# A change to a kernel

A Trainium2 kernel in raw Bass. Each change is traced through the code before it is run; then its result is given, and at the end why.

## The inputs

From the reference program:

~~~python
D_MODEL = 1024
BATCH = 1
SEQ = 1024
DEPTH = 1
DEC_BATCH = 8
DEC_SEQ = 1
PAST_LEN = 1024
PAGE_SIZE = 128
HEAD_DIM = 64
W_MIX = D_MODEL
W_SB = W_MIX // 2
W_FOX = W_MIX - W_SB
H_SB = W_SB // HEAD_DIM
H_FOX = W_FOX // HEAD_DIM
N_HEADS = H_SB + H_FOX
D_FF = 4 * D_MODEL
N_META = 16
Q_BLOCK = 128
N_IN = 3 * W_SB + 3 * W_FOX + H_FOX
EPS = 1e-6
NEG = -1e30
FORGET_BIAS_INIT = 2.0
kernel_name = "hymba_stickbreaking_fox_decode_step"
_drawn_inputs = setup_inputs
def setup_inputs(seed: int = 0) -> dict:
    key = jax.random.key(seed)
    ks = jax.random.split(key, 24)
    n_pages = PAST_LEN // PAGE_SIZE
    n_used = DEC_BATCH * n_pages
    n_pool = n_used + (n_used + 3) // 4
    nrm = lambda k, shape, s=1.0: jax.random.normal(k, shape, jnp.float32) * s
    gain = lambda k, shape: 1.0 + nrm(k, shape, 0.05)
    page_table = jax.random.permutation(ks[5], n_pool)[:n_used].reshape(DEC_BATCH, n_pages).astype(jnp.int32)
    return {
        "x_prompt": nrm(ks[0], (BATCH, SEQ, D_MODEL)),
        "x_sample": nrm(ks[1], (DEC_BATCH, DEC_SEQ, D_MODEL)),
        "cache_k": nrm(ks[2], (DEPTH, n_pool, PAGE_SIZE, N_HEADS, HEAD_DIM)),
        "cache_v": nrm(ks[3], (DEPTH, n_pool, PAGE_SIZE, N_HEADS, HEAD_DIM)),
        "cache_logf": jax.nn.log_sigmoid(FORGET_BIAS_INIT + nrm(ks[4], (DEPTH, n_pool, PAGE_SIZE, H_FOX))),
        "page_table": page_table,
        "meta_tokens": nrm(ks[6], (N_META, D_MODEL)),
        "norm_attn": gain(ks[7], (DEPTH, D_MODEL)),
        "w_in": nrm(ks[8], (DEPTH, D_MODEL, N_IN), D_MODEL ** -0.5),
        "b_forget": FORGET_BIAS_INIT + nrm(ks[9], (DEPTH, H_FOX), 0.5),
        "q_norm": gain(ks[10], (DEPTH, HEAD_DIM)),
        "k_norm": gain(ks[11], (DEPTH, HEAD_DIM)),
        "out_norm_sb": gain(ks[12], (DEPTH, W_SB)),
        "out_norm_fox": gain(ks[13], (DEPTH, W_FOX)),
        "w_out": nrm(ks[14], (DEPTH, W_MIX, D_MODEL), W_MIX ** -0.5),
        "norm_mlp": gain(ks[15], (DEPTH, D_MODEL)),
        "w_up": nrm(ks[16], (DEPTH, D_MODEL, D_FF), D_MODEL ** -0.5),
        "w_down": nrm(ks[17], (DEPTH, D_FF, D_MODEL), D_FF ** -0.5),
    }
def setup_inputs(seed=0):
    import zlib
    import numpy as np
    out = dict(_drawn_inputs(seed))
    spreads = {}
    factors = {}
    for name, (base, spread) in spreads.items():
        noise = np.random.default_rng([zlib.crc32(name.encode()), seed]).standard_normal(out[name].shape)
        drawn = base * np.exp(spread * noise) if base else spread * noise
        out[name] = __import__('jax').numpy.asarray(drawn.astype(out[name].dtype))
    for name, factor in factors.items():
        out[name] = (out[name] * factor).astype(out[name].dtype)
    return out
~~~

## The kernel

This version passes the check below. Parts that the changes do not touch are left out, as marked.

~~~python
from contextlib import ExitStack
import concourse.bass as bass
import concourse.mybir as mybir
from concourse.alu_op_type import AluOpType as ALU
F32 = mybir.dt.float32
F32R = mybir.dt.float32r
BF16 = mybir.dt.bfloat16
I32 = mybir.dt.int32
ACT = mybir.ActivationFunctionType
AX = mybir.AxisListType
P = 128
D = 1024
KT = D // P
META, SEQ = 16, 1024
TP = META + SEQ
NB = 8
T = TP + NB
HD = 64
H_SB = H_FOX = 8
NH = H_SB + H_FOX
PAIRS = NH // 2
PAGES = 8
EPS = 1e-6
SCALE = HD ** -0.5
NEG = -1e30
FF = 4 * D
BIG = float(2.0 ** 60)
TW = 1152
NBLK = TW // P
CH = [(0, 350), (350, 700), (700, T)]
QC = [(0, 350), (350, 700), (700, TP)]
UNITS = []
# ... lines 33 to 37 left out
NU = len(UNITS)
# ... lines 39 to 45 left out
def last_of_chunk(u):
    return UNITS[u][1] == 0
# ... lines 48 to 52 left out
def finished_before(u):
    return 2 * UNITS[u][0]
class Arena:
    def __init__(self, tensor, size):
        self.t, self.size, self.at = tensor, size, 0
    def take(self, *shape, part=P):
        n = 1
        for s in shape:
            n *= s
        assert self.at + n <= self.size, (self.at, n, self.size)
        ap = self.t[0:part, self.at:self.at + n]
        self.at += n
        if len(shape) == 2:
            ap = ap.rearrange("p (a b) -> p a b", a=shape[0])
        if len(shape) == 3:
            ap = ap.rearrange("p (a b c) -> p a b c", a=shape[0], b=shape[1])
        return ap
    def back(self, at=0):
        self.at = at
def f(ap):
    return ap.bitcast(F32)
def hymba_kernel(nc, x_prompt, x_sample, cache_k, cache_v, cache_logf, page_table, meta_tokens, norm_attn,
                 w_in, b_forget, q_norm, k_norm, out_norm_sb, out_norm_fox, w_out, norm_mlp, w_up, w_down,
                 y_prompt, y_sample, nk_prompt, nv_prompt, nl_prompt, nk_sample, nv_sample, nl_sample):
    ctx = ExitStack()
    with ctx:
# ... lines 79 to 84 stand in the diff
        ps = ctx.enter_context(nc.psum_tensor("ps", [P, 8, 512], F32))
        psf = ps[:, :, :].rearrange("p b n -> p (b n)")
        cf, cr, cb = arena(ctx, "const_f32", 688), arena(ctx, "const_f32r", 384, F32R), arena(
# ... lines 88 to 104 left out
                def _(sp):
                    for s in used:
                        sp.sem_clear(s)
# ... lines 108 to 111 left out
        with ExitStack() as keep:
# ... lines 113 to 120 left out
            with ExitStack() as st:
                fa, ra = arena(st, "gate_f32", 5000), arena(st, "gate_f32r", 2048, F32R)
# ... lines 123 to 135 stand in the diff
            hT = [ha.take(KT, T), ha.take(KT, T)]
            xa = arena(keep, "x_f32", KT * T)
# ... lines 138 to 161 left out
        block = st.enter_context(nc.Block())
# ... lines 163 to 171 left out
        def _(pool):
            for ap, start, _, _, _, _ in jobs:
                pool.memset(ap, start).then_inc(filled, 1)
            pool.wait_ge(filled, len(jobs))
            for ap, _, cm, step, op, fill in jobs:
                pool.affine_select(out=ap, in_=ap, compare_op=op, fill=fill, base=0, pattern=[[step, P]],
                                   channel_multiplier=cm).then_inc(built, 1)
        @block.scalar
        def _(act):
            act.preload_act_table_set("natural_log_exp_and_others")
# ... lines 182 to 200 left out
        last = pe.matmul(out, wlo[:, k, :], h[0][:, k, t0:t1], start=False, stop=(k == kt - 1))
    return last
def load_and_transpose(nc, fa, ps, c, xT, x_prompt, x_sample, meta_tokens, xT_d):
    nat = fa.take(4, D)
    xp = x_prompt[0]
    with ExitStack() as st:
        sem = lambda n: c["sems"](nc.semaphore(n))
        rows = [sem(f"rows{i}") for i in range(4)]
        turned, moved_a, moved_v, kept = sem("turned"), sem("moved_a"), sem("moved_v"), sem("kept")
        block = st.enter_context(nc.Block())
# ... lines 211 to 250 left out
        def _(act):
            moves(act, 0, moved_a, lambda o, i: act.activation(o, i, ACT.Copy))
        @block.vector
        def _(dve):
            moves(dve, 1, moved_v, dve.tensor_copy)
def rms(nc, tag, fa, ps, c, xT, groups, hT):
    at = fa.at
    sq, acc = fa.take(2, T), fa.take(T)
    gain = c["gain"]
    G = len(groups)
    with ExitStack() as st:
        sem = lambda n: c["sems"](nc.semaphore(f"{tag}_{n}"))
        gains, squared, added, summed, root, scaled, hi_done, lo_done = (sem(n) for n in (
            "gains", "squared", "added", "summed", "root", "scaled", "hi", "lo"))
        block = st.enter_context(nc.Block())
        @block.sync
        def _(sp):
            with nc.allow_non_contiguous_dma("gain columns"):
                for a, b, g in groups:
                    sp.dma_start(gain[:, a:b], g.rearrange("(k p) -> p k", p=P)).then_inc(gains, 16)
# ... lines 271 to 291 left out
        def _(pe):
            n = 0
            for gi, (a, b, _) in enumerate(groups):
                n += b - a
                pe.wait_ge(added, n)
                for ci, (t0, t1) in enumerate(CH):
                    if gi:
                        pe.wait_ge(root, 4 * gi)
                    pe.matmul(ps[:, ci, 0:t1 - t0], c["ones"], acc[:, t0:t1], start=True,
                              stop=True).then_inc(summed, 1)
# ... lines 302 to 330 left out
def forget_gates(nc, fa, ra, ps, c, hT, w_in, b_forget, nl_prompt, nl_sample):
    raw = fa.take(KT, P)
    whi, wlo = ra.take(KT, P), ra.take(KT, P)
    fb, e, lf = (fa.take(TW)[0:H_FOX, :] for _ in range(3))
    carry, lfn, nck = fa.take(H_FOX), c["lfn"], c["nck"]
    NF = H_FOX
    with ExitStack() as st:
        sem = lambda n: c["sems"](nc.semaphore(f"fg_{n}"))
        zeroed, loaded, whi_s, wlo_s, proj, biased, expd, capped, logd, gate, turned, nat, sums, stored, scan = (
            sem(n) for n in ("zeroed", "loaded", "whi", "wlo", "proj", "biased", "expd", "capped", "logd",
                             "gate", "turned", "nat", "sums", "stored", "scan"))
        block = st.enter_context(nc.Block())
# ... lines 343 to 356 left out
        def _(act):
            act.wait_ge(loaded, 32)
            act.activation(whi, raw, ACT.Copy).then_inc(whi_s, 1)
            for ci, (t0, t1) in enumerate(CH):
                act.wait_ge(proj, ci + 1)
                act.activation(fb[:, t0:t1], ps[0:NF, ci, 0:t1 - t0], ACT.Identity,
                               bias=c["bf"]).then_inc(biased, 1)
            act.wait_ge(biased, 3)
            act.activation(e[:, 0:T], fb[:, 0:T], ACT.Exp, scale=-1.0).then_inc(expd, 1)
            act.wait_ge(capped, 1)
            act.activation(e[:, 0:T], e[:, 0:T], ACT.Ln, bias=c["one"][0:NF, :]).then_inc(logd, 1)
# ... lines 368 to 387 left out
        def _(dve):
# ... lines 389 to 403 left out
            dve.scalar_tensor_tensor(nck, lfn.rearrange("p j h -> p h j"), -1.0, strict, ALU.mult,
                                     ALU.add).then_inc(scan, 1)
            n = 2
            for j in range(NBLK):
                dve.wait_ge(scan, n)
                dve.tensor_tensor(nck[:, :, j], nck[:, :, j], carry, ALU.subtract).then_inc(scan, 1)
# ... lines 410 to 445 stand in the diff
        nmh, nml = fa.take(NBLK).bitcast(BF16), fa.take(NBLK).bitcast(BF16)
        zc, ee, sph, spl = None, None, None, None
# ... lines 448 to 450 left out
    with ExitStack() as st:
        sem = lambda n: c["sems"](nc.semaphore(f"{tag}_{n}"))
        w_loaded = [sem("w_loaded0"), sem("w_loaded1")]
        w_hi, w_lo, proj, evac = sem("w_hi"), sem("w_lo"), sem("proj"), sem("evac")
        split_hi, split_lo, dup = sem("split_hi"), sem("split_lo"), sem("dup")
        k_turned, v_turned, k_nat, v_nat, v_hi, v_lo, stored, o_stored = (sem(n) for n in (
            "k_turned", "v_turned", "k_nat", "v_nat", "v_hi", "v_lo", "stored", "o_stored"))
        fin_moved, fin = sem("fin_moved"), sem("fin")
        pair_free, v_free = sem("pair_free"), sem("v_free")
# ... lines 460 to 467 stand in the diff
            e_done, z_kept, e_cap, l_done, sp_done, sph_done, spl_done, tri, x_done = (sem(n) for n in (
                "e_done", "z_kept", "e_cap", "l_done", "sp_done", "sph_done", "spl_done", "tri", "x_done"))
        block = st.enter_context(nc.Block())
        @block.sync
        def _(sp):
            if fox:
                with nc.allow_non_contiguous_dma("gain columns"):
                    for g, src in ((c["qg"], q_norm), (c["kg"], k_norm)):
# ... lines 476 to 481 stand in the diff
                for t in range(3):
                    if t == 2:
# ... lines 484 to 499 left out
                for nat, done, per, prompt, sample in ((kn, k_nat, 3, nk_prompt, nk_sample),
                                                       (vn, v_nat, 3, nv_prompt, nv_sample)):
                    sp.wait_ge(done, it * per + per)
                    rows = prompt[0, 0].rearrange("t h d -> t (h d)")[:, col]
                    sp.dma_start(rows[0:D, :].rearrange("(j p) n -> p j n", p=P), nat[:, 0:8, :]
                                 ).then_inc(stored, 16)
                    sp.dma_start(rows[D:TP, :], nat[0:META, 8, :]).then_inc(stored, 16)
                    sp.dma_start(sample[0, :, 0].rearrange("b h d -> b (h d)")[:, col],
# ... lines 508 to 517 stand in the diff
        @block.scalar
        def _(act):
            with act.Fori(0, N_IT) as it:
# ... lines 521 to 526 left out
                def take(t):
                    if t == 2:
                        act.wait_ge(v_free, it + 1)
                    for ci, (t0, t1) in enumerate(CH):
                        act.wait_ge(proj, it * 9 + 3 * t + ci + 1)
                        act.activation(dst[t][:, t0:t1], ps[:, ci, 0:t1 - t0], ACT.Copy,
                                       scale=SCALE if (t == 0 and not fox) else 1.0).then_inc(evac, 1)
# ... lines 534 to 572 left out
                for g in range(3):
# ... lines 574 to 579 left out
                    act.activation(vs[:, 4 * g:4 * g + w, :, 0:HD],
                                   vn[:, 4 * g:4 * g + w, :].rearrange("p j (h d) -> p j h d", h=2),
                                   ACT.Copy).then_inc(v_hi, 1)
                def finish(u):
                    act.wait_ge(pv_done, it * NU + u + 1)
                    cc, _, h, _, _, _ = UNITS[u]
                    n = finished_before(u) + h
                    if n:
# ... lines 588 to 599 stand in the diff
                    for h in range(2):
# ... lines 601 to 617 stand in the diff
                            _, _, _, q0, q1, _ = UNITS[s]
                            n = q1 - q0
# ... lines 620 to 622 left out
                            act.activation(ee[:, s % 4, 0:n], zc[:, s % 6, 0:n], ACT.Exp).then_inc(e_done, 1)
# ... lines 624 to 644 left out
        def _(dve):
# ... lines 646 to 650 left out
            with dve.Fori(0, N_IT) as it:
# ... lines 652 to 678 left out
                for g in range(3):
                    w = 4 if g < 2 else 1
                    dve.wait_ge(v_hi, it * 3 + g + 1)
                    dve.tensor_tensor(vs[:, 4 * g:4 * g + w, :, HD:P],
                                      vn[:, 4 * g:4 * g + w, :].rearrange("p j (h d) -> p j h d", h=2),
                                      f(vs[:, 4 * g:4 * g + w, :, 0:HD]), ALU.subtract).then_inc(v_lo, 1)
# ... lines 685 to 695 stand in the diff
                    n = finished_before(u) + h
                    q0, q1 = QC[cc]
                    o = vT[h * HD:(h + 1) * HD, q0:q1]
                    dve.wait_ge(fin_moved, it * 6 + n + 1)
                    if not fox:
                        dve.tensor_tensor(o, ps[0:HD, 5 + h, 0:q1 - q0], low_rows[0:HD, 0:q1 - q0], ALU.add
                                          ).then_inc(fin, 1)
# ... lines 703 to 710 stand in the diff
                        h, i = divmod(n, 9)
                        m = min(P, TP - i * P)
# ... lines 713 to 724 stand in the diff
                    dve.scalar_tensor_tensor(nml[:, 0:18], mx.rearrange("p h j -> p (h j)"), -1.0,
                                             nmh[:, 0:18], ALU.mult, ALU.subtract).then_inc(nm_l, 1)
                    for h in range(2):
# ... lines 728 to 739 stand in the diff
                            n = UNITS[s][4] - UNITS[s][3]
                            dve.wait_ge(z_done, it * NU + s + 1)
                            if s >= 6:
                                dve.wait_ge(pl_done, it * NU + s - 5)
# ... lines 744 to 767 left out
        if not fox:
            @block.gpsimd
            def _(pool):
                with pool.Fori(0, N_IT) as it:
                    for u in range(NU):
                        n = UNITS[u][4] - UNITS[u][3]
# ... lines 774 to 779 stand in the diff
                for t in range(3):
                    pe.wait_ge(w_lo, it * 3 + t + 1)
# ... lines 782 to 801 left out
                for g in range(3):
# ... lines 803 to 805 left out
                    last.then_inc(v_turned, 1)
                pe.wait_ge(k_nat, it * 3 + 3)
                pe.wait_ge(v_nat, it * 3 + 3)
                pe.wait_ge(v_lo, it * 3 + 3)
# ... lines 810 to 816 stand in the diff
                        off = q0 - j * P
                        pe.matmul(z[:, 0:mask], c["identb"],
# ... lines 819 to 824 left out
                    last.then_inc(z_done, 1)
                def values(u):
                    cc, j, h, q0, q1, _ = UNITS[u]
# ... lines 828 to 844 stand in the diff
                    cc, _, h, q0, q1, _ = UNITS[u]
                    n, off = q1 - q0, q0 - QC[cc][0]
                    first = which == "ntri" and first_of_chunk(u)
# ... lines 848 to 853 left out
                    pe.matmul(ps[:, 3 + h, off:off + n], c[which], sph[:, u % 5, 0:n], start=first, stop=False,
                              skip_group_check=True)
                    pe.matmul(ps[:, 3 + h, off:off + n], c[which], spl[:, u % 5, 0:n], start=False, stop=True,
                              skip_group_check=True).then_inc(tri, 1)
# ... lines 858 to 870 stand in the diff
                            w = i * P + m
# ... lines 872 to 879 stand in the diff
                                pe.matmul(psf[:, base + k0:base + k1], q, kb[h * HD:(h + 1) * HD, k0:k1],
                                          start=True, stop=True)
                            last = pe.matmul(psf[:, base + i * P:base + w], c["identb"],
# ... lines 883 to 886 left out
                    for h in range(2):
                        for j in range(NBLK):
# ... lines 889 to 891 left out
                            last = pe.matmul(o, nml[:, h * 9 + j:h * 9 + j + 1].broadcast_to([P, P]),
                                             c["identb"], start=False, stop=True, skip_group_check=True)
# ... lines 894 to 906 stand in the diff
                        if s < NU:
                            if s >= 3:
# ... lines 909 to 911 left out
                            sums(s - 5, "nrest")
                        if 3 <= s <= NU + 2:
# ... lines 914 to 925 stand in the diff
    z_ = fa.take(NB, PAGES, H_SB)
    later, laterf = fa.take(NB, PAGES, H_SB), fa.take(NB, PAGES, H_FOX)
    t_ = fa.take(NB, PAGES, H_FOX)
    rowb = fa.take(2, NB, H_FOX)
    mx, m_all, es, rs, den = (fa.take(NBH) for _ in range(5))
    mxc = fa.take(1)
    qn, kn, own = fa.take(D // 2)[0:NB, :], fa.take(D // 2)[0:NB, :], fa.take(H_FOX)[0:NB, :]
    vn = fa.take(D // 2)[0:NB, :]
    pt = fa.take(NBP)[0:1, :].bitcast(I32)
# ... lines 935 to 939 left out
    SS = S[:, :, :, 0:H_SB]
    rows = lambda ap: ap[0].rearrange("r h d -> r (h d)")
# ... lines 942 to 1000 stand in the diff
        act_d, dve_d, pe_d, pool_d, load_d, v_used, own_d, own_in, pt2 = (sem(n) for n in (
            "act", "dve", "pe", "pool", "load", "v_used", "own", "own_in", "pt2"))
        block = st.enter_context(nc.Block())
        @block.sync
        def _(sp):
            sp.dma_start(qn, qn_d[:, D // 2:D]).then_inc(load_d, 16)
            sp.dma_start(kn, nk_sample[0, :, 0].rearrange("b h d -> b (h d)")[:, D // 2:D]).then_inc(load_d, 16)
            sp.dma_start(vn, nv_sample[0, :, 0].rearrange("b h d -> b (h d)")[:, D // 2:D]).then_inc(load_d, 16)
            sp.dma_start(rowb[:, 0], nl_sample[0, :, 0, :].partition_broadcast(P)).then_inc(load_d, 16)
            sp.wait_ge(own_d, 2)
            sp.dma_start(row_d[:, 0:H_FOX], own).then_inc(own_in, 16)
            sp.wait_ge(own_in, 16)
            sp.dma_start(rowb[:, 1], row_d[:, 0:H_FOX].partition_broadcast(P)).then_inc(own_in, 16)
# ... lines 1014 to 1128 left out
        def _(dve):
            dve_program(dve, False)
        @block.gpsimd
        def _(pool):
            pool.memset(dmask, 1.0).then_inc(pool_d, 1)
            pool.memset(qsel, 0.0).then_inc(pool_d, 1)
            pool.wait_ge(pool_d, 2)
            for cc in range(4):
                part = dmask[32 * cc:32 * cc + 32]
                pool.affine_select(out=part, in_=part, compare_op=ALU.is_equal, fill=0.0, base=0,
                                   pattern=[[-1, NH], [0, HD]], channel_multiplier=1).then_inc(pool_d, 1)
                pool.memset(qsel[32 * cc:32 * cc + 32, cc:cc + 1], 1.0).then_inc(pool_d, 1)
# ... lines 1141 to 1183 left out
    done = c["sems"](nc.semaphore("reloaded"))
    with nc.Block() as block:
        @block.sync
        def _(sp):
            sp.dma_start(oT[:, :, 0:TP], oT_d.rearrange("k p t -> p k t")).then_inc(done, 16)
            sp.dma_start(xT, xT_d.rearrange("k p t -> p k t")).then_inc(done, 16)
            sp.wait_ge(done, 32)
        @block.vector
        def _(dve):
            dve.tensor_copy(oT[:, :, TP:T], c["o_sample"])
def out_projection(nc, fa, ra, ps, c, hT, xT, w_out):
    raw, whi, wlo = fa.take(4, KT, P), ra.take(2, KT, P), ra.take(2, KT, P)
    N = KT // 4
    with ExitStack() as st:
        sem = lambda n: c["sems"](nc.semaphore(f"wo_{n}"))
        loaded = [sem(f"loaded{i}") for i in range(4)]
        w_hi, w_lo, proj, added = sem("hi"), sem("lo"), sem("proj"), sem("added")
        block = st.enter_context(nc.Block())
        @block.sync
        def _(sp):
            for t in range(KT):
                if t >= 4:
                    sp.wait_ge(w_lo, t - 3)
                sp.dma_start(raw[:, t % 4], w_out[0][:, t * P:(t + 1) * P].rearrange("(k p) n -> p k n", p=P)
                             ).then_inc(loaded[t % 4], 16)
        @block.scalar
        def _(act):
            for t in range(KT):
                act.wait_ge(loaded[t % 4], 16 * (t // 4 + 1))
                if t >= 2:
                    act.wait_ge(proj, 3 * (t - 1))
                act.activation(whi[:, t % 2], raw[:, t % 4], ACT.Copy).then_inc(w_hi, 1)
# ... lines 1216 to 1230 left out
        def _(pe):
            for t in range(KT):
                pe.wait_ge(w_lo, t + 1)
                for ci, (t0, t1) in enumerate(CH):
                    if t >= 2:
                        pe.wait_ge(added, 3 * (t - 2) + ci + 1)
                    product(pe, ps[:, 3 * (t % 2) + ci, 0:t1 - t0], whi[:, t % 2], wlo[:, t % 2], hT, t0, t1, KT
                            ).then_inc(proj, 1)
def mlp(nc, fa, ra, ps, c, hT, xT, w_up, w_down):
    G = 4
    JOBS = 2 * G
    N_GROUPS = FF // (G * P)
    raw, whi, wlo = fa.take(4, KT * P), ra.take(4, KT * P), ra.take(4, KT * P)
# ... lines 1244 to 1250 left out
        sem = lambda n: c["sems"](nc.semaphore(f"mlp_{n}"))
        loaded = [sem(f"loaded{i}") for i in range(4)]
        w_hi, w_lo, done = sem("w_hi"), sem("w_lo"), sem("done")
        relu_d, sq_d, u_hi, u_lo, down_added = (sem(n) for n in ("relu", "sq", "u_hi", "u_lo", "down_added"))
        block = st.enter_context(nc.Block())
# ... lines 1256 to 1360 left out
    nat = fa.take(4, D)
    with ExitStack() as st:
        sem = lambda n: c["sems"](nc.semaphore(f"y_{n}"))
        stored = [sem(f"stored{i}") for i in range(4)]
        turned, moved_a, moved_v = sem("turned"), sem("moved_a"), sem("moved_v")
        block = st.enter_context(nc.Block())
# ... lines 1367 to 1384 left out
        def _(pe):
            for i in range(NBLK):
                m = min(P, T - i * P)
                for g in range(2):
                    if i >= 2:
                        pe.wait_ge(moved_v if g else moved_a, i - 1)
                    for k in range(4):
                        last = pe.transpose(ps[0:m, 2 * (i % 2) + g, k * P:(k + 1) * P],
                                            xT[:, 4 * g + k, i * P:i * P + m], c["ident"])
                    last.then_inc(turned, 1)
# ... lines 1395 to 1402 left out
        def _(act):
            moves(act, 0, moved_a, lambda o, i: act.activation(o, i, ACT.Copy))
        @block.vector
        def _(dve):
            moves(dve, 1, moved_v, dve.tensor_copy)
# ... lines 1408 to 1423 left out
    for i, shape in enumerate(_OUTS):
# ... lines 1425 to 1428 left out
~~~

## The check

Each version is built for the chip and then run in the instruction-level simulator with its race detector on. The run must end, and the outputs must be finite and agree with the reference within bounds. A version can fail by a data race, a semaphore race, a deadlock, NaN or inf, wrong values, a read of memory that it has not written, or a refusal by the build. The simulator fills memory that was never written with NaN and refuses most reads of bytes that still belong to an earlier tile.

## Change 1, to the kernel above

~~~diff
--- before.py
+++ after.py
@@ -79,6 +79,7 @@
         xT_d = nc.dram_tensor("xT_scratch", [KT, P, T], F32).ap()
         oT_d = nc.dram_tensor("oT_scratch", [KT, P, TP], F32).ap()
         qn_d = nc.dram_tensor("q_sample_scratch", [NB, NH * HD], F32).ap()
+        s_d = nc.dram_tensor("sample_scores_scratch", [PAIRS // 2, P, NB * PAGES * 4], F32).ap()
         row_d = nc.dram_tensor("row_scratch", [NB, 2 * H_FOX], F32).ap()
         def arena(stack, name, size, dtype=F32):
             return Arena(stack.enter_context(nc.sbuf_tensor(name, [P, size], dtype)), size)
@@ -123,13 +124,13 @@
                 forget_gates(nc, fa, ra, ps, c, hT, w_in, b_forget, nl_prompt, nl_sample)
             clear_semaphores()
             with ExitStack() as st:
-                fa, ra = arena(st, "pair_f32", 14100), arena(st, "pair_f32r", 20808, F32R)
+                fa, ra = arena(st, "pair_f32", 7704), arena(st, "pair_f32r", 15208, F32R)
                 head_pairs(nc, fa, ra, ps, psf, c, hT, w_in, q_norm, k_norm, nk_prompt, nv_prompt, nk_sample,
-                           nv_sample, qn_d, oT_d)
+                           nv_sample, qn_d, oT_d, s_d, cache_k, page_table)
         clear_semaphores()
         with ExitStack() as st:
             fa = arena(st, "decode_f32", 50000)
-            decode(nc, fa, ps, psf, c, cache_k, cache_v, cache_logf, page_table, qn_d, row_d, nk_sample,
+            decode(nc, fa, ps, psf, c, cache_k, cache_v, cache_logf, page_table, qn_d, row_d, s_d, nk_sample,
                    nv_sample, nl_sample)
         with ExitStack() as keep:
             ha = arena(keep, "h_normed2", 2 * KT * T, F32R)
@@ -410,36 +411,47 @@
                 dve.tensor_tensor(carry, carry, ps[:, 5, j * NF:(j + 1) * NF], ALU.add).then_inc(scan, 1)
                 n += 2
 def head_pairs(nc, fa, ra, ps, psf, c, hT, w_in, q_norm, k_norm, nk_prompt, nv_prompt, nk_sample, nv_sample,
-               qn_d, oT_d):
+               qn_d, oT_d, s_d, cache_k, page_table):
+    nat = fa.take(2, TW)
+    kn, vn = (nat[:, g].rearrange("p (a n) -> p a n", n=P) for g in range(2))
     b = dict(
-        qT=fa.take(T), kT=fa.take(TW), vT=fa.take(TW), raw=fa.take(2, KT, P), kn=fa.take(NBLK, P),
-        vn=fa.take(NBLK, P),
+        qT=fa.take(T), kT=fa.take(TW), vT=fa.take(TW), raw=fa.take(2, KT, P), nat=nat, kn=kn, vn=vn,
         qh=ra.take(2, T), ql=ra.take(2, T), ks=ra.take(2, TW), vs=ra.take(NBLK, 2, P),
-        whi=ra.take(2, KT, P), wlo=ra.take(2, KT, P), hi=ra.take(TW), lo=ra.take(TW),
-        ph=ra.take(3, 350), pl=ra.take(3, 350))
+        whi=ra.take(2, KT, P), wlo=ra.take(2, KT, P), hi=ra.take(TW), lo=ra.take(TW))
     with nc.Block() as block:
         @block.vector
         def _(dve):
             dve.memset(b["kT"], 0.0)
             dve.memset(b["vT"], 0.0)
-    f1, r1 = fa.at, ra.at
     for fox in range(2):
-        fa.back(f1)
-        ra.back(r1)
-        pair_loop(nc, fox, fa, ra, ps, psf, c, b, hT, w_in, q_norm, k_norm, nk_prompt, nv_prompt, nk_sample,
-                  nv_sample, qn_d, oT_d)
+        with ExitStack() as st:
+            size_f, size_r = (8472, 2800) if fox else (3500, 5600)
+            fa = Arena(st.enter_context(nc.sbuf_tensor(f"heads{fox}_f32", [P, size_f], F32)), size_f)
+            ra = Arena(st.enter_context(nc.sbuf_tensor(f"heads{fox}_f32r", [P, size_r], F32R)), size_r)
+            pair_loop(nc, fox, fa, ra, ps, psf, c, b, hT, w_in, q_norm, k_norm, nk_prompt, nv_prompt,
+                      nk_sample, nv_sample, qn_d, oT_d, s_d, cache_k, page_table)
 def pair_loop(nc, fox, fa, ra, ps, psf, c, b, hT, w_in, q_norm, k_norm, nk_prompt, nv_prompt, nk_sample,
-              nv_sample, qn_d, oT_d):
-    qT, kT, vT, raw, kn, vn, qh, ql, ks, vs, whi, wlo, hi, lo, ph, pl = (b[n] for n in (
-        "qT", "kT", "vT", "raw", "kn", "vn", "qh", "ql", "ks", "vs", "whi", "wlo", "hi", "lo", "ph", "pl"))
+              nv_sample, qn_d, oT_d, s_d, cache_k, page_table):
+    qT, kT, vT, raw, kn, vn, qh, ql, ks, vs, whi, wlo, hi, lo = (b[n] for n in (
+        "qT", "kT", "vT", "raw", "kn", "vn", "qh", "ql", "ks", "vs", "whi", "wlo", "hi", "lo"))
     dst = [qT, kT, vT]
     low_rows = qT
     N_IT = PAIRS // 2
+    FL = 4
+    RP = 4 if fox else 3
+    ph, pl = ra.take(RP, 350), ra.take(RP, 350)
+    Z = [0, 1, 2, 7] if fox else [0, 1, 2]
+    NZ = len(Z)
     if fox:
         rs = fa.take(T)
-        prob = fa.take(3, 350)
+        prob = fa.take(5, 350)
+        dec_s = fa.take(2 * NB, 16)
+        dec_q = b["nat"][:, :, 0:NB * P].rearrange("p g (b n) -> p g b n", b=NB)
+        dec_k = [raw[:, i].rearrange("p k n -> p (k n)").rearrange("p (q g n) -> p q g n", q=PAGES // 2, g=2)
+                 for i in range(2)]
+        pt = fa.take(NB * PAGES)[0:1, :].bitcast(I32)
         half = lambda: fa.take(T // 2).bitcast(BF16)
-        nckb = fa.take(TP)
+        nckb = [fa.take(TP), fa.take(TP)]
         mrh, mrl = [half(), half()], [half(), half()]
         qb, kb, junk = fa.take(TW // 2).bitcast(BF16), half(), rs.bitcast(BF16)
         nckp, mx = fa.take(2, NBLK), fa.take(2, NBLK)
@@ -460,8 +472,11 @@
         z_done, p_done, ph_done, pl_done, pv_done = (sem(n) for n in (
             "z_done", "p_done", "ph_done", "pl_done", "pv_done"))
         if fox:
-            g_loaded, squared, ssum, root, normed, fin_part = (sem(n) for n in (
-                "g_loaded", "squared", "ssum", "root", "normed", "fin_part"))
+            g_loaded, squared, ssum, root, normed, fin_part, den_log, den_inv = (sem(n) for n in (
+                "g_loaded", "squared", "ssum", "root", "normed", "fin_part", "den_log", "den_inv"))
+            pt_in, dq_in, dk_in, dk_mult, dk_free, ds_stored, dstep, carry = (sem(n) for n in (
+                "pt_in", "dq_in", "dk_in", "dk_mult", "dk_free", "ds_stored", "dstep", "carry"))
+            dk_in = [dk_in, sem("dk_in1")]
             qkb, nck_ps, nck_sb, s_done, mxd, nm_h, nm_l, mr_ps, mr_h, mr_l, setup, stepped = (sem(n) for n in (
                 "qkb", "nck_ps", "nck_sb", "s_done", "mxd", "nm_h", "nm_l", "mr_ps", "mr_h", "mr_l", "setup", "stepped"))
         else:
@@ -476,6 +491,8 @@
                         for h in range(2):
                             sp.dma_start(g[h * HD:(h + 1) * HD, :], src[0].rearrange("(d a) -> d a", a=1)
                                          ).then_inc(g_loaded, 16)
+                sp.dma_start(pt, page_table.rearrange("(a b) n -> a (b n)", a=1)).then_inc(pt_in, 16)
+                sp.wait_ge(pt_in, 16)
             sp.sem_inc(pair_free, 1)
             sp.sem_inc(v_free, 1)
             with sp.Fori(0, N_IT) as it:
@@ -508,10 +525,35 @@
                                  nat[META:META + NB, 8, :]).then_inc(stored, 16)
                 with nc.allow_non_contiguous_dma("eight columns"):
                     sp.dma_start(qn_d[:, col].rearrange("b n -> n b"), qT[:, TP:T]).then_inc(stored, 16)
+                if fox:
+                    sp.wait_ge(v_lo, it * 3 + 3)
+                    sp.wait_ge(stored, it * 112 + 112)
+                    sp.sem_inc(carry, 1)
+                    for g in range(2):
+                        sp.dma_start(dec_q[:, g], qn_d[:, bass.ds(it * P + g * 512, P)].partition_broadcast(P)
+                                     ).then_inc(dq_in, 16)
+                    with sp.Fori(0, NB) as b_:
+                        for p in range(PAGES):
+                            page = sp.value_load(pt[0:1, bass.ds(b_ * PAGES + p, 1)], min_val=0,
+                                                 max_val=cache_k.shape[1] - 1)
+                            half_, slot = p // (PAGES // 2), p % (PAGES // 2)
+                            if slot == 0:
+                                sp.wait_ge(dk_free, it * (2 * NB) + b_ * 2 + half_ + 1)
+                                sp.sem_inc(carry, 1)
+                            src = cache_k[0, bass.ds(page, 1)].rearrange("a r h d -> r (a h d)").rearrange(
+                                "r (g n) -> r g n", g=2)[:, :, bass.ds(it * P, P)]
+                            sp.dma_start(dec_k[half_][:, slot], src).then_inc(dk_in[half_], 16)
+                    sp.wait_ge(dk_free, it * (2 * NB) + 2 * NB + 2)
+                    sp.sem_inc(carry, 1)
+                    sp.dma_start(s_d[bass.ds(it, 1)].rearrange("a p n -> p (a n)"),
+                                 dec_s.rearrange("p b n -> p (b n)")).then_inc(ds_stored, 16)
                 sp.wait_ge(fin, it * 6 + 6)
                 sp.dma_start(oT_d[bass.ds(it + fox * N_IT, 1)].rearrange("a p t -> p (a t)"), vT[:, 0:TP]
                              ).then_inc(o_stored, 16)
-                sp.wait_ge(stored, it * 112 + 112)
+                if fox:
+                    sp.wait_ge(ds_stored, it * 16 + 16)
+                else:
+                    sp.wait_ge(stored, it * 112 + 112)
                 sp.sem_inc(pair_free, 1)
                 sp.wait_ge(o_stored, it * 16 + 16)
                 sp.sem_inc(v_free, 1)
@@ -588,12 +630,16 @@
                         act.wait_ge(fin, it * 6 + n)
                     w = QC[cc][1] - QC[cc][0]
                     act.activation(low_rows[0:HD, 0:w], ps[HD:P, 5 + h, 0:w], ACT.Copy).then_inc(fin_moved, 1)
+                    if fox:
+                        inv = low_rows[0:HD, 400:400 + w]
+                        act.activation(inv, ps[0:HD, 3 + h, 0:w], ACT.Ln).then_inc(den_log, 1)
+                        act.wait_ge(den_log, it * 6 + finished_before(u) + h + 1)
+                        act.activation(inv, inv, ACT.Exp, scale=-1.0).then_inc(den_inv, 1)
                 if fox:
                     for h in range(2):
+                        base = 5 * 512 * (1 - h)
                         act.wait_ge(nck_ps, it * 2 + h + 1)
-                        if h:
-                            act.wait_ge(mxd, it * 18 + 9)
-                        act.activation(nckb, psf[:, 5 * 512:5 * 512 + TP], ACT.Copy).then_inc(nck_sb, 1)
+                        act.activation(nckb[h], psf[:, base:base + TP], ACT.Copy).then_inc(nck_sb, 1)
                     act.wait_ge(mxd, it * 18 + 18)
                     act.activation(nmh[:, 0:18], mx.rearrange("p h j -> p (h j)"), ACT.Copy,
                                    scale=-1.0).then_inc(nm_h, 1)
@@ -601,17 +647,17 @@
                         act.wait_ge(mr_ps, it * 2 + h + 1)
                         act.activation(mrh[h][:, 0:TP], psf[:, 5 * 512 * h:5 * 512 * h + TP],
                                        ACT.Copy).then_inc(mr_h, 1)
-                    for s in range(NU + 3):
+                    for s in range(NU + FL):
                         if s < NU:
                             cc, j, h, q0, q1, _ = UNITS[s]
                             n = q1 - q0
                             act.wait_ge(z_done, it * NU + s + 1)
-                            if s >= 3:
-                                act.wait_ge(pl_done, it * NU + s - 2)
-                            act.activation(prob[:, s % 3, 0:n], ps[:, s % 3, 0:n], ACT.Exp,
+                            if s >= 5:
+                                act.wait_ge(pl_done, it * NU + s - 4)
+                            act.activation(prob[:, s % 5, 0:n], ps[:, Z[s % NZ], 0:n], ACT.Exp,
                                            bias=nckp[:, h, j:j + 1]).then_inc(p_done, 1)
-                        if s >= 3 and last_of_chunk(s - 3):
-                            finish(s - 3)
+                        if s >= FL and last_of_chunk(s - FL):
+                            finish(s - FL)
                 else:
                     for s in range(NU + 7):
                         if s < NU:
@@ -685,11 +731,11 @@
                 def split_p(u, src):
                     n = UNITS[u][4] - UNITS[u][3]
                     dve.wait_ge(p_done, it * NU + u + 1)
-                    if u >= 3:
-                        dve.wait_ge(pv_done, it * NU + u - 2)
-                    dve.tensor_copy(ph[:, u % 3, 0:n], src).then_inc(ph_done, 1)
+                    if u >= RP:
+                        dve.wait_ge(pv_done, it * NU + u - RP + 1)
+                    dve.tensor_copy(ph[:, u % RP, 0:n], src).then_inc(ph_done, 1)
                     dve.wait_ge(ph_done, it * NU + u + 1)
-                    dve.tensor_tensor(pl[:, u % 3, 0:n], src, f(ph[:, u % 3, 0:n]), ALU.subtract
+                    dve.tensor_tensor(pl[:, u % RP, 0:n], src, f(ph[:, u % RP, 0:n]), ALU.subtract
                                       ).then_inc(pl_done, 1)
                 def finish(u):
                     cc, _, h, _, _, _ = UNITS[u]
@@ -703,8 +749,8 @@
                     else:
                         t0, t1 = low_rows[0:HD, 0:q1 - q0], low_rows[0:HD, 400:400 + q1 - q0]
                         dve.tensor_tensor(t0, ps[0:HD, 5 + h, 0:q1 - q0], t0, ALU.add).then_inc(fin_part, 1)
-                        dve.reciprocal(t1, ps[0:HD, 3 + h, 0:q1 - q0]).then_inc(fin_part, 1)
-                        dve.wait_ge(fin_part, it * 12 + 2 * n + 2)
+                        dve.wait_ge(den_inv, it * 6 + n + 1)
+                        dve.wait_ge(fin_part, it * 6 + n + 1)
                         dve.tensor_tensor(o, t0, t1, ALU.mult).then_inc(fin, 1)
                 if fox:
                     for n in range(18):
@@ -713,12 +759,13 @@
                         w = i * P + m
                         base = 5 * 512 * (n % 2)
                         dve.wait_ge(s_done, it * 18 + n + 1)
-                        dve.wait_ge(nck_sb, it * 2 + h + 1)
+                        if n < 2:
+                            dve.wait_ge(nck_sb, it * 2 + 2)
                         if n:
                             dve.wait_ge(mxd, it * 18 + n)
                         dve.sem_inc(stepped, 1)
                         dve.tensor_tensor_reduce(out=junk[:, 0:w], in0=psf[:, base:base + w],
-                                                 in1=nckb[:, 0:w], scale=1.0, scalar=NEG, op0=ALU.add,
+                                                 in1=nckb[h][:, 0:w], scale=1.0, scalar=NEG, op0=ALU.add,
                                                  op1=ALU.max, accum_out=mx[:, h, i:i + 1]).then_inc(mxd, 1)
                     dve.wait_ge(nm_h, it + 1)
                     dve.wait_ge(mxd, it * 18 + 18)
@@ -728,12 +775,11 @@
                         dve.wait_ge(mr_h, it * 2 + h + 1)
                         dve.tensor_tensor(mrl[h][:, 0:TP], psf[:, 5 * 512 * h:5 * 512 * h + TP],
                                           mrh[h][:, 0:TP], ALU.subtract).then_inc(mr_l, 1)
-                    for s in range(NU + 3):
-                        if 1 <= s <= NU:
-                            u = s - 1
-                            split_p(u, prob[:, u % 3, 0:UNITS[u][4] - UNITS[u][3]])
-                        if s >= 3 and last_of_chunk(s - 3):
-                            finish(s - 3)
+                    for u in range(NU + FL):
+                        if u < NU:
+                            split_p(u, prob[:, u % 5, 0:UNITS[u][4] - UNITS[u][3]])
+                        if u >= FL and last_of_chunk(u - FL):
+                            finish(u - FL)
                 else:
                     for s in range(NU + 7):
                         if s < NU:
@@ -774,6 +820,34 @@
                         pool.wait_ge(sph_done, it * NU + u + 1)
                         pool.tensor_tensor(spl[:, u % 5, 0:n], ee[:, u % 4, 0:n], f(sph[:, u % 5, 0:n]),
                                            ALU.subtract).then_inc(spl_done, 1)
+        else:
+            @block.gpsimd
+            def _(pool):
+                pool.sem_inc(dk_free, 2)
+                with pool.Fori(0, N_IT) as it:
+                    pool.wait_ge(dq_in, it * 32 + 32)
+                    pool.wait_ge(pair_free, it + 1)
+                    pool.sem_inc(dstep, 1)
+                    with pool.Fori(0, NB) as b_:
+                        for half_ in range(2):
+                            k = dec_k[half_]
+                            pool.wait_ge(dk_in[half_], it * (64 * NB) + b_ * 64 + 64)
+                            pool.sem_inc(dstep, 1)
+                            q = dec_q[:, :, bass.ds(b_, 1), :].rearrange("p g a n -> p a g n")
+                            pool.tensor_tensor(k, k, q.broadcast_to([P, PAGES // 2, 2, P]), ALU.mult
+                                               ).then_inc(dk_mult, 1)
+                            x = k.rearrange("p q g (h d) -> p (q g h) d", h=2)
+                            w, n = HD // 2, 1
+                            while w > 1:
+                                pool.wait_ge(dk_mult, it * (12 * NB) + b_ * 12 + half_ * 6 + n)
+                                pool.tensor_tensor(x[:, :, 0:w], x[:, :, 0:w], x[:, :, w:2 * w], ALU.add
+                                                   ).then_inc(dk_mult, 1)
+                                w, n = w // 2, n + 1
+                            pool.wait_ge(dk_mult, it * (12 * NB) + b_ * 12 + half_ * 6 + n)
+                            pool.sem_inc(dstep, 1)
+                            pool.tensor_tensor(dec_s[:, bass.ds(b_ * 2 + half_, 1), :].rearrange(
+                                "p a n -> p n a"), x[:, :, 0:1], x[:, :, 1:2], ALU.add).then_inc(dk_free, 1)
+                    pool.sem_inc(dstep, 1)
         @block.tensor
         def _(pe):
             with pe.Fori(0, N_IT) as it:
@@ -810,7 +884,7 @@
                 def scores(s, extra):
                     cc, j, h, q0, q1, mask = UNITS[s]
                     n = q1 - q0
-                    z = ps[:, s % 3, 0:n]
+                    z = ps[:, Z[s % NZ], 0:n]
                     key = ks[:, h, j * P:(j + 1) * P]
                     pe.matmul(z, key, qh[:, h, q0:q1], start=True, stop=False)
                     if mask:
@@ -828,17 +902,22 @@
                     n, off = q1 - q0, q0 - QC[cc][0]
                     first, end = first_of_chunk(u), last_of_chunk(u)
                     if first and cc:
-                        pe.wait_ge(fin, it * 6 + 2 * (cc - 1) + h + 1)
+                        done = it * 6 + 2 * (cc - 1) + h + 1
+                        if fox:
+                            pe.wait_ge(fin_part, done)
+                            pe.wait_ge(den_log, done)
+                        else:
+                            pe.wait_ge(fin, done)
                     pe.wait_ge(pl_done, it * NU + u + 1)
                     acc = ps[:, 5 + h, off:off + n]
                     v = vs[:, j, h, :]
-                    pe.matmul(acc, v, ph[:, u % 3, 0:n], start=first, stop=False, skip_group_check=True)
-                    last = pe.matmul(acc, v, pl[:, u % 3, 0:n], start=False, stop=end, skip_group_check=True)
+                    pe.matmul(acc, v, ph[:, u % RP, 0:n], start=first, stop=False, skip_group_check=True)
+                    last = pe.matmul(acc, v, pl[:, u % RP, 0:n], start=False, stop=end, skip_group_check=True)
                     if fox:
                         den = ps[:, 3 + h, off:off + n]
-                        pe.matmul(den, c["rones"], ph[:, u % 3, 0:n], start=first, stop=False,
+                        pe.matmul(den, c["rones"], ph[:, u % RP, 0:n], start=first, stop=False,
                                   skip_group_check=True)
-                        last = pe.matmul(den, c["rones"], pl[:, u % 3, 0:n], start=False, stop=end,
+                        last = pe.matmul(den, c["rones"], pl[:, u % RP, 0:n], start=False, stop=end,
                                          skip_group_check=True)
                     last.then_inc(pv_done, 1)
                 def sums(u, which):
@@ -858,13 +937,13 @@
                 if fox:
                     pe.wait_ge(qkb, it * 2 + 2)
                     for h in range(2):
-                        if h:
-                            pe.wait_ge(mxd, it * 18 + 8)
+                        base = 5 * 512 * (1 - h)
                         for j in range(NBLK):
-                            last = pe.matmul(psf[:, 5 * 512 + j * P:5 * 512 + (j + 1) * P],
+                            last = pe.matmul(psf[:, base + j * P:base + (j + 1) * P],
                                              nckp[:, h, j:j + 1].broadcast_to([P, P]), c["ident"],
                                              start=(j % 4 == 0), stop=True, skip_group_check=True)
                         last.then_inc(nck_ps, 1)
+                    for h in range(2):
                         for i in range(9):
                             n = 9 * h + i
                             m = min(P, TP - i * P)
@@ -872,8 +951,8 @@
                             base = 5 * 512 * (n % 2)
                             if n >= 2:
                                 pe.wait_ge(mxd, it * 18 + n - 1)
-                            if n % 2 and i < 2:
-                                pe.wait_ge(nck_sb, it * 2 + h + 1)
+                            if n < 2:
+                                pe.wait_ge(nck_sb, it * 2 + 2 - n)
                             q = qb[h * HD:(h + 1) * HD, i * P:(i + 1) * P]
                             for k0 in range(0, w, 512):
                                 k1 = min(w, k0 + 512)
@@ -894,13 +973,13 @@
                         last.then_inc(mr_ps, 1)
                     pe.wait_ge(mr_l, it * 2 + 2)
                     pe.wait_ge(dup, it * 192 + 192)
-                    for s in range(NU + 2):
+                    for s in range(NU + FL - 1):
                         if s < NU:
-                            if s >= 3:
-                                pe.wait_ge(p_done, it * NU + s - 2)
+                            if s >= NZ:
+                                pe.wait_ge(p_done, it * NU + s - NZ + 1)
                             scores(s, True)
-                        if s >= 2:
-                            values(s - 2)
+                        if s >= FL - 1:
+                            values(s - FL + 1)
                 else:
                     pe.wait_ge(dup, it * 192 + 192)
                     for s in range(NU + 6):
@@ -914,12 +993,11 @@
                             sums(s - 3, "ntri")
                         if s >= 6:
                             values(s - 6)
-def decode(nc, fa, ps, psf, c, cache_k, cache_v, cache_logf, page_table, qn_d, row_d, nk_sample, nv_sample,
+def decode(nc, fa, ps, psf, c, cache_k, cache_v, cache_logf, page_table, qn_d, row_d, s_d, nk_sample, nv_sample,
            nl_sample):
     NBP, NBH = NB * PAGES, NB * H_FOX
-    V_SLOTS = 20
-    kp, S = fa.take(PAGES, D), fa.take(NB, PAGES, 32)
-    qB = fa.take(NB, D)
+    V_SLOTS = 32
+    S, s_in = fa.take(NB, PAGES, 32), fa.take(PAIRS // 2, NB * PAGES * 4)
     lfp = fa.take(NB, PAGES, H_FOX)
     sp_ = fa.take(NB, PAGES, H_SB)
     e_ = fa.take(NB, PAGES, H_SB)
@@ -942,59 +1020,30 @@
     flat = lambda ap: ap.rearrange("p b q h -> p (b q h)")
     with ExitStack() as st:
         sem = lambda n: c["sems"](nc.semaphore(f"d_{n}"))
-        k_in = [sem(f"k_in{i}") for i in range(PAGES)]
-        pt_in, q_in, multiplied, own_mult, reduced, lf_in, stepped, stepped_v = (sem(n) for n in (
-            "pt", "q", "mult", "own_mult", "red", "lf", "stepped", "stepped_v"))
-        POOL_PAGES = [0, 1, 3, 4, 6]
+        pt_in, scores_in, lf_in = sem("pt"), sem("scores"), sem("lf")
         block = st.enter_context(nc.Block())
         @block.sync
         def _(sp):
             sp.dma_start(pt, page_table.rearrange("(a b) n -> a (b n)", a=1)).then_inc(pt_in, 16)
+            sp.dma_start(s_in, s_d.rearrange("i p n -> p i n")).then_inc(scores_in, 16)
             sp.wait_ge(pt_in, 16)
-            def page_loads(b, wait):
+            with sp.Fori(0, NB) as b:
                 for p in range(PAGES):
                     page = sp.value_load(pt[0:1, bass.ds(b * PAGES + p, 1)], min_val=0,
                                          max_val=cache_k.shape[1] - 1)
-                    if wait:
-                        sp.wait_ge(reduced, b * PAGES + p - 7)
-                    sp.dma_start(kp[:, p, :], rows(cache_k[0, bass.ds(page, 1)])).then_inc(k_in[p], 16)
                     sp.dma_start(lfp[:, bass.ds(b, 1), p, :].rearrange("p a h -> p (a h)"),
                                  cache_logf[0, bass.ds(page, 1)].rearrange("a r h -> r (a h)")
                                  ).then_inc(lf_in, 16)
-            page_loads(0, False)
-            sp.dma_start(qB, qn_d.partition_broadcast(P)).then_inc(q_in, 16)
-            with sp.Fori(1, NB) as b:
-                page_loads(b, True)
             sp.wait_ge(lf_in, 16 * NBP)
-        @block.gpsimd
-        def _(pool):
-            pool.wait_ge(q_in, 16)
-            with pool.Fori(0, NB) as b:
-                for p in POOL_PAGES:
-                    pool.wait_ge(k_in[p], b * 16 + 16)
-                    pool.sem_inc(stepped, 1)
-                    pool.tensor_tensor(kp[:, p, :], kp[:, p, :],
-                                       qB[:, bass.ds(b, 1), :].rearrange("p a n -> p (a n)"), ALU.mult
-                                       ).then_inc(multiplied, 1)
         @block.vector
         def _(dve):
             dve.memset(S[:, :, :, NH:32], 0.0)
-            dve.wait_ge(q_in, 16)
-            with dve.Fori(0, NB) as b:
-                for p in range(PAGES):
-                    if p in POOL_PAGES:
-                        dve.wait_ge(multiplied, b * len(POOL_PAGES) + POOL_PAGES.index(p) + 1)
-                    else:
-                        dve.wait_ge(k_in[p], b * 16 + 16)
-                        dve.sem_inc(stepped_v, 1)
-                        dve.tensor_tensor(kp[:, p, :], kp[:, p, :],
-                                          qB[:, bass.ds(b, 1), :].rearrange("p a n -> p (a n)"), ALU.mult
-                                          ).then_inc(own_mult, 1)
-                        n = [x for x in range(PAGES) if x not in POOL_PAGES]
-                        dve.wait_ge(own_mult, b * len(n) + n.index(p) + 1)
-                    dve.tensor_reduce(S[:, bass.ds(b, 1), p, 0:NH].rearrange("p a h -> p (a h)"),
-                                      kp[:, p, :].rearrange("p (h d) -> p h d", d=HD), AX.X, ALU.add
-                                      ).then_inc(reduced, 1)
+            dve.wait_ge(scores_in, 16)
+            heads = S[:, :, :, 0:NH].rearrange("p b q (g i h) -> p (b q) g i h", g=2, i=PAIRS // 2)
+            for i in range(PAIRS // 2):
+                for g in range(2):
+                    dve.tensor_copy(heads[:, :, g, i, :], s_in[:, i].rearrange(
+                        "p (m g h) -> p m g h", g=2, h=2)[:, :, g, :])
     with ExitStack() as st:
         sem = lambda n: c["sems"](nc.semaphore(f"e_{n}"))
         v_in = [sem(f"v_in{i}") for i in range(V_SLOTS)]
~~~

### Trace

1. Hunks in order.
 - `s_d` is a new DRAM scratch, [4, 128, 256].
 - The pair arenas shrink to 7704 and 15208. Each `fox` pass opens its own tensors (8472/2800 or 3500/5600).
 - `kn`, `vn` become views of `nat`. In fox, `dec_q` aliases `nat` and `dec_k` aliases `raw`.
 - Ring depths become `RP`, `FL`, `Z` (bank 7 added), `prob` 5, and two `nckb`.
 - New semaphores: `den_log`, `den_inv`, `pt_in`, `dq_in`, `dk_in`×2, `dk_mult`, `dk_free`, `ds_stored`, `dstep`, `carry`.
 - SP loads queries and K pages and stores scores. ACT forms 1/den by Ln and Exp. DVE drops its reciprocal.
 - GpSimd computes the dot products. PE gets new waits and depths.
 - `decode` reads `s_d`, and `V_SLOTS` becomes 32.

2. Space. `pair_f32`: 2304+1048+1152+1152+2048 = 7704, exact. `pair_f32r`: 2096·2+2304·2+2048·2+1152·2 = 15200 of 15208. Fox f32: 1048+1750+256+64+2080+2096+576+524+18+18+9+9 = 8448 of 8472. Fox f32r: 2·4·350 = 2800. The fox peak is (7704+15208+8472+2800)·4 = 136736 bytes, against (14100+20808)·4 = 139632 before. It shrinks, so SBUF holds it. The stick-breaking scratch appears to need 2100+1400 and 2100+3500 from the moduli 6, 4, 3, 5, which fills 3500 and 5600; its `take` lines are left out.

3. Does `dec_q` overwrite `kn`/`vn` while they are needed? SP first does `sp.wait_ge(v_lo, it * 3 + 3)` and `sp.wait_ge(stored, it * 112 + 112)`. Seven stores of 16 (three kn, three vn, one qn) make 112. Each `v_lo` follows its `v_hi`, so both engine reads of `vn` are over. The same `stored` wait lands `qn_d` before it is read back; its g=0 half came from the earlier stick-breaking pass, whose last trip waited on `stored` too.

4. Does `dec_k` overwrite `raw` during weight conversion? `v_lo` at 3 lies behind the V projection, which PE starts after `pe.wait_ge(w_lo, it * 3 + t + 1)` with t=2, itself behind the conversion. The next trip's weight loads come after SP's wait for `dk_free` at `it*16+18`, so the alias holds both ways.

5. Semaphore arithmetic by hand.
 - `dk_free` starts at 2. Trip it=0, b=0 needs 1 then 2. b=1, half 0 needs 3, the first finished half. b=7, half 1 needs 16. The end needs 18 = 2+16. At it=1 the first need is 17, already met.
 - `dk_in[half]` gets 4·16 = 64 per b and 512 per trip, matching `it * (64 * NB) + b_ * 64 + 64`. No DMA of the next group starts before the group is consumed, so partial counts do not mix.
 - `dk_mult`: one multiply plus adds at w=32,16,8,4,2 make 6 per half, 12 per b. The final wait has n=6.
 - `dq_in` is 32 per trip.
 All these counts match, and each dependent Pool op waits on its producer.

6. Could `dec_s` be rewritten before its store? Pool waits `pair_free` at it+1. SP raises that for the next trip only after `sp.wait_ge(ds_stored, it * 16 + 16)`. The same increment precedes any next write of `kn` if its writers keep the ordering they needed against the store DMAs; their own wait lines are left out.

7. Shapes and order. `dec_k` is [P,4,2,128] in 1024 words; `x` is [P,16,64]. `q` broadcasts [P,1,2,128] to [P,4,2,128], three free dims. All operands are SBUF, which GpSimd may use. A score lands at (b·2+half)·16 + slot·4 + g·2 + h = (b·8+page)·4 + g·2 + h, and all 256 are written. `decode` reads `(m g h)` and stores head g·8+2i+h. The loads take columns it·128+g·512, which are heads 8g+2it and its neighbour, so the mapping agrees.

8. The `nck` setup. h=0 goes to banks 5–7, h=1 to banks 0–2. Scores n=0 (banks 0–2) wait `nck_sb` 2, and n=1 (banks 5–7) waits 1. DVE waits 2 before its first read, covering `nckb[1]` at n=9. ACT needs only `nck_ps`, which PE raises before any score, so no cycle arises. ACT's wait for 18 `mxd` protects `nckb` for the next trip.

9. Bank 7 as a score slot. Unit 3 writes it after `pe.wait_ge(mr_l, it * 2 + 2)`, when DVE's last setup read is over. Unit 7 waits `p_done` 4, meaning unit 3's Exp. In the tail, `values(NU-1)` waits the last `pl_done`, so PE enters the next trip with every Exp read complete.

10. Ring reuse. Exp of unit 5 into prob slot 0 waits `pl_done` 1. `split_p(4)` waits `pv_done` 1, and PE does `values(0)` at step 3. ACT finishes u at step u+4 after PE's step u+3. Can the chunk crossing lock? `values(u)` at PE step u+3 wants the finish of the same head's previous chunk. If heads alternate, that is u−2, finished by ACT and DVE at step u+2, which needs scores(u+2), `pl_done(u-3)`, `pv_done(u-2)` and, where n is not 0, the `fin` of an earlier finish, none of which waits for `values(u)`. Separate heads would leave more distance. `UNITS` is left out, but neither layout forms a cycle.

11. The new finish. Are banks 3+h and 5+h read out before PE restarts them? Bank 5+h has the ACT copy, then the DVE add after `fin_moved`, ending in `fin_part`, now one per finish, six per trip. Bank 3+h has only Ln, ending in `den_log`. PE waits for both. The in-place Exp waits `den_log`; DVE waits `den_inv` and `fin_part`. ACT rewrites `low_rows` only after `fin` n. The columns end at 750, below `qT[:, TP:T]`. The denominator contains the row maximum's term near 1, so Ln is finite. The Trainium skill's activation page puts exp and ln in the preloaded set, with exp error near 165 ULP, a small relative error.

12. `decode`. `scores_in` gates the copies; memset columns 16–31 and copied columns 0–15 are disjoint; `lf_in` totals 1024. Space loses 16384 words for `kp` and `qB` and gains 1024; twelve more slots of probably 1024 words give 12288, a net fall. The slot lines are left out, as is any further use of `kp` or `qB`.

13. Weighing. No printed line leaves a race, cycle or bad index. The riskiest new access is the page DMA into `raw` through `dec_k`, closed by the `v_lo` wait before it and the `dk_free` wait at 18 after it. Remaining doubt sits in omitted lines and in double dynamic offsets. A pass is the forecast.

Verdict before the run: it passes the check (chance of passing: 80 in 100).

### Result

The version passed the check.

## Why change 1 passed

A near version failed with a data race:

~~~text
RaceCondition: Single-core race (core 0)
WRITE(pair_f32) without proper synchronization with prior op READ(pair_f32) which is DVE instruction #1009, but this WRITE is only synchronized with DVE instructions through #1006. The current op is SDMA packets on HWDGE queue of SP (qSPDynamicHW) engines 0,1,2,3,4,5,6,7,8,9,10,11,12,13,14,15 (#138 on engine 0).
Prior Instruction I-3828 : DVE TensorTensor wait:S[fx_v_hi]>=R[DVE_tmp_3783] out=[dt.float32r@pair_f32r_set+6560:[[15208, 128], [128, 8], [1, 64]]] in=[dt.float32@pair_f32_set+1152:[[7704, 128], [1, 512]], dt.float32@pair_f32r_set+6496:[[15208, 128], [128, 8], [1, 64]]] op=AluOpType.subtract  update:S[fx_v_lo]++1
[cut]
~~~

From that version to this one:

~~~diff
--- before.py
+++ after.py
@@ -527,4 +527,5 @@
                     sp.dma_start(qn_d[:, col].rearrange("b n -> n b"), qT[:, TP:T]).then_inc(stored, 16)
                 if fox:
+                    sp.wait_ge(v_lo, it * 3 + 3)
                     sp.wait_ge(stored, it * 112 + 112)
                     sp.sem_inc(carry, 1)
~~~

The place most easily broken is the aliasing of `dec_q` onto `nat`, that is onto `kn` and `vn`. SP's query DMAs, `sp.dma_start(dec_q[:, g], ...)`, overwrite bytes from which DVE still computes the low half of V: `dve.tensor_tensor(vs[..., HD:P], vn[...], f(vs[..., 0:HD]), ALU.subtract).then_inc(v_lo, 1)`.

The line that keeps it right is `sp.wait_ge(v_lo, it * 3 + 3)`. The three groups each raise `v_lo` once per trip, and each follows its `v_hi`, so ACT's reads of `vn` are over too. `sp.wait_ge(stored, it * 112 + 112)` covers only the DMA stores, six that read `kn` and `vn` and the one of `qT` to `qn_d`; it says nothing of DVE.

The near version lacks just that line. Its message names a READ of `pair_f32` by DVE TensorTensor I-3828, input `pair_f32_set+1152`, which is the start of `vn` (the second 1152-word half of `nat`), update `fx_v_lo`, against a WRITE from the SP queue. That is the g=1 query load, likely, since the message does not print the writer's operand.

The rule is in the message: a write needs synchronization with the prior read. The code's wait supplies it. In the earlier kernel `kn` and `vn` were buffers of their own, with no `dec_q` over them.

The trace in hindsight. Step 3 decided it: it asked whether `dec_q` overwrites `vn` and closed the question with the `v_lo` wait, whose removal the near version shows to race. Recounted: 7·16 = 112 for `stored`; `dk_free` reaches 2+16 = 18 in the first trip; 6 per half and 12 per b for `dk_mult`; 64 per b on each `dk_in`; fox f32 8448 of 8472. Steps 2, 6, 10 and 12 rested partly on left-out lines (stick-breaking `take` calls, the writers of `kn`, `UNITS`, the V slots). The pass settles these doubts for the simulator, and that the double dynamic offsets build. It does not settle behaviour on a chip, not run.

To carry over. When a new DMA target is laid over an existing buffer, list every reader of the old contents, engine reads as well as stores, and find a wait on the DMA's queue for the last of each; a wait on the stores does not by itself cover a compute engine's read.
